# A change to a kernel

A Trainium2 kernel in raw Bass. Each change is traced through the code before it is run; then its result is given, and at the end why.

## The inputs

From the reference program:

~~~python
D_MODEL = 2048
BATCH = 1
SEQ = 512
DEPTH = 1
DEC_BATCH = 8
DEC_SEQ = 8
PAST_LEN = 4096
PAGE_SIZE = 128
HEAD_DIM = 128
N_Q_HEADS = 8
N_KV_HEADS = 2
ATTN_W = N_Q_HEADS * HEAD_DIM
KV_W = N_KV_HEADS * HEAD_DIM
LRU_W = D_MODEL // 2
N_LRU_BLOCKS = 8
LRU_BLOCK = LRU_W // N_LRU_BLOCKS
CONV_W = 4
LRU_C = 8.0
MIX_W = ATTN_W + LRU_W
IN_W = ATTN_W + 2 * KV_W + 2 * LRU_W
D_FF = 4 * D_MODEL
WINDOW = 128
ATTN_BLOCK = WINDOW
N_BUCKETS = 32
MAX_DISTANCE = 128
N_META = 16
EPS = 1e-6
kernel_name = "hymba_griffin_swa_sink_hybrid_step"
_drawn_inputs = setup_inputs
def setup_inputs(seed: int = 0) -> dict:
    key = jax.random.key(seed)
    ks = jax.random.split(key, 32)
    f32 = jnp.float32
    def nrm(k, shape, scale):
        return jax.random.normal(k, shape, f32) * scale
    kv_buf = min(WINDOW, PAST_LEN)
    u = jax.random.uniform(ks[15], (DEPTH, LRU_W), f32, 0.9, 0.999)
    a0 = u ** (1.0 / LRU_C)
    lru_lambda = jnp.log(a0) - jnp.log1p(-a0)
    return {
        "x_prompt": nrm(ks[0], (BATCH, SEQ, D_MODEL), 1.0),
        "x_sample": nrm(ks[1], (DEC_BATCH, DEC_SEQ, D_MODEL), 1.0),
        "cache_k_win": nrm(ks[2], (DEPTH, DEC_BATCH, kv_buf, N_KV_HEADS, HEAD_DIM), 1.0),
        "cache_v_win": nrm(ks[3], (DEPTH, DEC_BATCH, kv_buf, N_KV_HEADS, HEAD_DIM), 1.0),
        "state_conv": nrm(ks[4], (DEPTH, DEC_BATCH, CONV_W - 1, LRU_W), 1.0),
        "state_lru": nrm(ks[5], (DEPTH, DEC_BATCH, LRU_W), 0.5),
        "meta_tokens": nrm(ks[6], (N_META, D_MODEL), 1.0),
        "norm_mix_g": 1.0 + nrm(ks[7], (DEPTH, D_MODEL), 0.02),
        "w_in": nrm(ks[8], (DEPTH, D_MODEL, IN_W), D_MODEL ** -0.5),
        "conv_w": nrm(ks[9], (DEPTH, CONV_W, LRU_W), CONV_W ** -0.5),
        "conv_b": nrm(ks[10], (DEPTH, LRU_W), 0.01),
        "w_gate_a": nrm(ks[11], (DEPTH, N_LRU_BLOCKS, LRU_BLOCK, LRU_BLOCK), LRU_BLOCK ** -0.5),
        "b_gate_a": nrm(ks[12], (DEPTH, LRU_W), 0.01),
        "w_gate_x": nrm(ks[13], (DEPTH, N_LRU_BLOCKS, LRU_BLOCK, LRU_BLOCK), LRU_BLOCK ** -0.5),
        "b_gate_x": nrm(ks[14], (DEPTH, LRU_W), 0.01),
        "lru_lambda": lru_lambda,
        "attn_sinks": nrm(ks[16], (DEPTH, N_Q_HEADS), 1.0),
        "rel_bias": nrm(ks[17], (N_BUCKETS, N_Q_HEADS), 0.5),
        "attn_out_g": 1.0 + nrm(ks[18], (DEPTH, ATTN_W), 0.02),
        "rec_out_g": 1.0 + nrm(ks[19], (DEPTH, LRU_W), 0.02),
        "w_out": nrm(ks[20], (DEPTH, MIX_W, D_MODEL), MIX_W ** -0.5),
        "norm_mlp_g": 1.0 + nrm(ks[21], (DEPTH, D_MODEL), 0.02),
        "w_up": nrm(ks[22], (DEPTH, D_MODEL, D_FF), D_MODEL ** -0.5),
        "w_down": nrm(ks[23], (DEPTH, D_FF, D_MODEL), D_FF ** -0.5),
        "final_norm_g": 1.0 + nrm(ks[24], (D_MODEL,), 0.02),
    }
def setup_inputs(seed=0):
    import zlib
    import numpy as np
    out = dict(_drawn_inputs(seed))
    spreads = {}
    factors = {'b_gate_a': 24.069,
     'b_gate_x': 8.0,
     'attn_sinks': 8.0,
     'attn_out_g': 72.186,
     'rec_out_g': 68.452,
     'norm_mlp_g': 13.315,
     'final_norm_g': 22.616}
    for name, (base, spread) in spreads.items():
        noise = np.random.default_rng([zlib.crc32(name.encode()), seed]).standard_normal(out[name].shape)
        drawn = base * np.exp(spread * noise) if base else spread * noise
        out[name] = __import__('jax').numpy.asarray(drawn.astype(out[name].dtype))
    for name, factor in factors.items():
        out[name] = (out[name] * factor).astype(out[name].dtype)
    return out
~~~

## The kernel

This version passes the check below. Parts that the changes do not touch are left out, as marked.

~~~python
from contextlib import ExitStack
import numpy as np
import concourse.bass as bass
from concourse import mybir
F32 = mybir.dt.float32
F32R = mybir.dt.float32r
ALU = mybir.AluOpType
ACT = mybir.ActivationFunctionType
AX = mybir.AxisListType
P = 128
D_MODEL = 2048
SEQ = 512
META = 16
DEC_B = 8
DEC_T = 8
HEADS = 8
KV = 2
GQ = HEADS // KV
WINDOW = 128
LRU_W = 1024
NB = LRU_W // P
# ... lines 22 to 24 left out
BUCKETS = 32
EPS = 1e-6
TP = META + SEQ
TS = DEC_B * DEC_T
T = TP + TS
HALF = T // 2
TA = T - META
HA = TA // 2
KT = D_MODEL // P
BANK = 512
SEQ_S = HIST + DEC_T
CONV_IN = HIST + TP + DEC_B * SEQ_S
LT = CONV_IN - HIST
LH = LT // 2
S0 = TP + HIST
SLAB_K = 8
SLAB = SLAB_K * P
RING = 4
RAW = 2
SLABS_REC = 2 * NB * 2
SLABS_QKV = (HEADS + 2 * KV) * 2
SLABS_IN = SLABS_REC + SLABS_QKV
SLABS_OUT = KT * 2
FC = 8
CHUNKS = D_FF // P // FC
SLABS_CHUNK = FC * 2 + KT
S_OUT = SLABS_IN
S_MLP = SLABS_IN + SLABS_OUT
SLABS = S_MLP + CHUNKS * SLABS_CHUNK
# ... lines 54 to 59 stand in the diff
GELU_C = float(np.sqrt(2.0 / np.pi))
GELU_K = 0.044715 ** 0.5
_COLS = [("g_mix", KT), ("conv_w", CONV_W * NB), ("conv_b", NB), ("b_a", NB), ("b_x", NB), ("lam", NB),
         ("g_att", HEADS), ("g_rec", NB), ("g_mlp", KT), ("g_fin", KT), ("sink_p", HEADS), ("sink_s", KV),
# ... lines 64 to 69 left out
NPAR = _at
# ... lines 71 to 75 left out
        return 0, META + P, [(0, META, 0), (1, P, META)]
    return META + (i - 1) * P, 2 * P, [(i, P, 0), (i + 1, P, P)]
class Steps:
    def __init__(self, eng, sem):
# ... lines 80 to 89 stand in the diff
    gy_dram = nc.dram_tensor("gy_dram", [HEADS, P, GY], F32, kind="Internal")
    base = (nc.sbuf_base + 31) // 32 * 32
    TILE = T * 4
    top = [base]
# ... lines 94 to 99 left out
    def small(name, shape, dt=F32):
        return sb(name, shape, dt, region(4 * int(np.prod(shape))))
# ... lines 102 to 104 left out
    act_hi = sb("act_hi", [KT, T], F32R, reg_a)
    act_lo = sb("act_lo", [KT, T], F32R, reg_a + KT * TILE)
    w_raw = small("w_raw", [RAW, SLAB])
    w_hi = small("w_hi", [RING, SLAB_K, P], F32R)
    w_lo = small("w_lo", [RING, SLAB_K, P], F32R)
    par = small("par", [NPAR])
    con = small("con", [2, P])
    gate_w = small("gate_w", [2, P])
    rb = small("rb", [T])
    acc = small("acc", [T])
    sq = small("sq", [2, T])
    conv_out = small("conv_out", [NB, 9, HIST])
    lru_out = small("lru_out", [NB, 1 + DEC_B])
# ... lines 118 to 127 stand in the diff
    x_raw = sb("x_raw", [KT, T], F32, reg_x)
    h_res = sb("h_res", [KT, T], F32, reg_x)
    xp = sb("xp", [CONV_IN], F32, reg_x)
    LB = (CONV_IN * 4 + 31) // 32 * 32
# ... lines 132 to 155 left out
    oneh = sb("oneh", [GY], F32, reg_h + NB * TILE)
    relb = sb("relb", [HEADS], F32, reg_h + NB * TILE + 4 * GY)
    gym = sb("gym", [GY], F32, reg_h + NB * TILE + 4 * GY + 32)
    gy = sb("gy", [GY], F32, reg_h + NB * TILE + 8 * GY + 32)
    ps = ctx.enter_context(nc.psum_tensor("ps", [P, 8, BANK], F32))
    def sem(name):
        return ctx.enter_context(nc.semaphore(name))
    raw_landed = [sem(f"raw_landed{i}") for i in range(RAW)]
    x_landed = [sem(f"x_landed{i}") for i in range(8)]
    h_landed = [sem(f"h_landed{i}") for i in range(4)]
    par_landed = sem("par_landed")
    con_landed = sem("con_landed")
    rel_landed = sem("rel_landed")
    gate_landed = sem("gate_landed")
# ... lines 170 to 172 left out
    hi_ready = sem("hi_ready")
    lo_ready = sem("lo_ready")
    slab_used = sem("slab_used")
    group_out = sem("group_out")
    xhi_ready = sem("xhi_ready")
    xlo_ready = sem("xlo_ready")
    x_squared = sem("x_squared")
# ... lines 180 to 185 stand in the diff
    sp_exp = sem("sp_exp")
    sp_ready = sem("sp_ready")
    hist_ready = sem("hist_ready")
    pads_ready = sem("pads_ready")
# ... lines 190 to 197 left out
    tanh_x = sem("tanh_x")
# ... lines 199 to 202 left out
    rec_added = sem("rec_added")
    rec_scaled = sem("rec_scaled")
    vt_ready = sem("vt_ready")
    v_copied = sem("v_copied")
# ... lines 207 to 218 left out
    h_added = sem("h_added")
# ... lines 220 to 223 left out
    stored = sem("stored")
    dve_step = sem("dve_step")
    act_step = sem("act_step")
    pool_step = sem("pool_step")
    def col(name, i=0, n=1):
        a = COL[name][0]
        return par[:, a + i:a + i + n]
    def dcol(name, i):
        return par[:, bass.ds(i + COL[name][0], 1)]
    def acc_pair(b, width=HA):
        return ps[:, 2 * b:2 * b + 2, 0:width]
    def live(buf, k=None):
        return halves(buf[:, META:T] if k is None else buf[:, k, META:T])
# ... lines 237 to 248 left out
    def halves(ap):
        return ap.rearrange("p (h n) -> p h n", h=2)
    block = ctx.enter_context(nc.Block())
    @block.sync
    def _(sp):
        def raw_load(i, slot, wait):
            if wait:
                sp.wait_ge(hi_ready, i * RAW + (slot - 1))
                sp.wait_ge(lo_ready, i * RAW + (slot - 1))
# ... lines 258 to 278 stand in the diff
            sp.wait_ge(y_ready, m + 1)
            sp.dma_start(y_t[m], h_res[:, m, META:T]).then_inc(stored, 16)
# ... lines 281 to 315 stand in the diff
        def gates(n):
            pe.wait_ge(conv_ready, n + 1)
            pe.wait_ge(gate_landed, (n + 1) * 16)
            for gi in range(2):
                for half in range(2):
# ... lines 321 to 338 stand in the diff
        with pe.Fori(0, KV) as j:
            group(j * 2 + 2 * NB, j * 4 + SLABS_REC, 0, 0, act_hi, act_lo, meta=True)
            group(j * 2 + 2 * NB + 1, j * 4 + SLABS_REC + 2, 2, 1, act_hi, act_lo, meta=True)
# ... lines 342 to 348 stand in the diff
                nc.tensor.transpose(ps[:, 4 + i // 4, (i % 4) * P:(i % 4 + 1) * P],
                                    kv[:, KV + g, META + b * P:META + (b + 1) * P], ident)
        for g in range(KV):
            nc.tensor.transpose(ps[0:META, 6, g * P:(g + 1) * P], kv[:, KV + g, 0:META], ident)
# ... lines 353 to 359 stand in the diff
            kind, i, g = UNITS[u]
            b0 = 4 + 2 * (u % 2)
            if u >= 2:
                pe.wait_ge(exp_ready, u - 1)
            if kind == "prompt":
                k0, nk, _ = keys_of(i)
                for h in range(GQ):
                    ins = nc.tensor.matmul(ps[:, b0 + h // 2, (h % 2) * 2 * P:(h % 2) * 2 * P + nk],
                                           q[:, g * GQ + h, META + i * P:META + (i + 1) * P], kv[:, g, k0:k0 + nk],
                                           start=True, stop=True)
            else:
                nc.tensor.matmul(ps[:, b0, P:P + TS], q_s[:, g, i * P:(i + 1) * P], kv[:, g, TP:T],
                                 start=True, stop=True)
                for b in range(4):
                    ins = nc.tensor.matmul(ps[32 * b:32 * b + 32, b0, 0:P],
# ... lines 375 to 425 left out
            pe.wait_ge(xhi_ready, KT + 8 + k + 1)
            pe.wait_ge(xlo_ready, KT + 8 + k + 1)
        pe.wait_ge(pt_copied, NU)
        slab(S_OUT, 0, 0, act_hi, act_lo, 8, True, False, rec_ready_k)
# ... lines 430 to 436 stand in the diff
            for b in range(2):
                pe.wait_ge(group_out, j * 2 + G_OUT + b - 1)
                slab(j * 4 + S_OUT + 2 * b, 2 * b, b, act_hi, act_lo, 8, True, False)
                slab(j * 4 + S_OUT + 2 * b + 1, 2 * b + 1, b, act_hi, act_lo, 0, False, True)
# ... lines 441 to 451 stand in the diff
                pe.wait_ge(group_out, g + b - 1)
# ... lines 453 to 459 stand in the diff
            down_four(g1, s1, lambda k: pe.wait_ge(hid_ready, c * FC + k + 1))
            with pe.Fori(1, KT // 4) as m:
                down_four(g1 + m * 4, s1 + m * 4)
        chunk(0, True)
        with pe.Fori(1, CHUNKS) as c:
# ... lines 465 to 470 stand in the diff
        def w_high(s, slot, free=True):
            act.wait_ge(raw_landed[slot % RAW], s * 8 + (16 - 8 * (slot % RAW)))
            if free:
# ... lines 474 to 504 stand in the diff
            act.wait_ge(group_out, n * 2 + 1)
            act.wait_ge(hist_ready, n + 1)
            nc.scalar.activation(xc[:, :], xp[:, 0:LT], ACT.Identity, bias=dcol("conv_b", n),
                                 scale=dcol("conv_w", n)).then_inc(tap0_ready, 1)
        def square_rec(n):
            act.wait_ge(rec_ready, n + 1)
            act.wait_ge(rec_added, n)
# ... lines 512 to 517 left out
        def gates(n):
            act.wait_ge(gates_ready, n + 1)
            nc.scalar.activation(t_a[:, :].rearrange("p (h n) -> p h n", h=2), ps[:, 4:6, 0:LH], ACT.Tanh,
                                 bias=half_b[:, 0, bass.ds(n, 1)], scale=0.5).then_inc(tanh_a, 1)
            nc.scalar.activation(t_x[:, :].rearrange("p (h n) -> p h n", h=2), ps[:, 6:8, 0:LH], ACT.Tanh,
                                 bias=half_b[:, 1, bass.ds(n, 1)], scale=0.5).then_inc(tanh_x, 1)
            act.wait_ge(tanh_a, n + 1)
            nc.scalar.activation(t_a[:, :], t_a[:, :], ACT.Tanh, bias=sp2[:, bass.ds(n, 1)],
                                 scale=sp2[:, bass.ds(n, 1)]).then_inc(tau_ready, 1)
            act.wait_ge(tau_ready, n + 1)
            nc.scalar.activation(t_s[:, :], t_a[:, :], ACT.Sqrt).then_inc(sqrt_ready, 1)
        with act.Fori(0, NB) as n:
# ... lines 530 to 538 left out
            high(7)
            gates(n)
            act.dma_start(gate_w[:, :, :], w_gates[n + 1]).then_inc(gate_landed, 16)
            square_rec(n)
# ... lines 543 to 550 stand in the diff
        nc.scalar.activation(v_tok[0:META, 0, :, :], ps[0:META, 6, 0:KV * P].rearrange("p (g d) -> p g d", g=KV),
# ... lines 552 to 557 stand in the diff
        act.dma_start(lru_o, lru_out[:, :, :]).then_inc(stored, 16)
        act.dma_start(kv_t, kv[:, :, TP - WINDOW:T]).then_inc(stored, 16)
# ... lines 560 to 566 stand in the diff
                    act.dma_start(bias_s[32 * b:32 * b + 32, i, g, 0:P],
                                  bass.AP(gy_dram, g * GQ * P * GY + P - 1, [[P * GY, GQ], [GY - 1, DEC_T], [1, P]]))\
                        .then_inc(bias_landed, 16)
                    act.dma_start(bias_s[32 * b:32 * b + 32, i, g, P + DEC_T * (4 * i + b):P + DEC_T * (4 * i + b + 1)],
# ... lines 571 to 579 left out
        def exps(u):
            kind, i, g = UNITS[u]
            act.wait_ge(negmax_ready, u + 1)
            if kind == "prompt":
                nk = keys_of(i)[1]
                nc.scalar.activation(stat[:, u % 2, 4, :], stat[:, u % 2, 2, :], ACT.Exp).then_inc(act_step, 1)
                for h in range(GQ):
                    ins = nc.scalar.activation(probs[:, u % 2, h, 0:nk], probs[:, u % 2, h, 0:nk], ACT.Exp,
                                               bias=stat[:, u % 2, 1, h:h + 1], accum_out=stat[:, u % 2, 3, h:h + 1])
# ... lines 589 to 620 left out
        act.wait_ge(o_ready, NU)
        act.wait_ge(negmax_ready, NU)
        act.wait_ge(stored, 16 * 5)
# ... lines 624 to 630 stand in the diff
        def high_and_square(j):
            for b in range(2):
                w_high(j * 4 + S_OUT + 4 + 2 * b, 2 * b)
                w_high(j * 4 + S_OUT + 4 + 2 * b + 1, 2 * b + 1)
                act.wait_ge(group_out, j * 2 + G_OUT + b + 1)
                if isinstance(j, int) and j == 0:
                    nc.scalar.activation(sq[:, b, META:T], h_res[:, b, META:T], ACT.Square).then_inc(h_squared, 1)
                else:
                    act.wait_ge(h_added, j * 2 + b - 1)
                    nc.scalar.activation(sq[:, b, META:T], live_at(h_f, j * 2 + b), ACT.Square)\
                        .then_inc(h_squared, 1)
        high_and_square(0)
        with act.Fori(1, KT // 2) as j:
# ... lines 644 to 650 stand in the diff
        def chunk(c, last):
            s = c * SLABS_CHUNK + S_MLP
            with act.Fori(0, FC // 2) as f:
# ... lines 654 to 661 left out
            else:
                for m in range(KT):
                    if m + 4 < KT:
                        w_high(SLABS - KT + m + 4, m % 4)
                    act.wait_ge(group_out, G_MLP + CHUNKS * G_CHUNK - KT + m + 1)
                    act.wait_ge(h_added, KT + m - 1)
                    nc.scalar.activation(sq[:, m % 2, META:T], h_res[:, m, META:T], ACT.Square).then_inc(h_squared, 1)
# ... lines 669 to 675 stand in the diff
        def w_low(s, slot, free=True):
            pool.wait_ge(raw_landed[slot % RAW], s * 8 + (16 - 8 * (slot % RAW)))
            pool.wait_ge(hi_ready, s + 1)
            if free:
# ... lines 680 to 695 stand in the diff
        nc.gpsimd.tensor_copy(sample(xp, S0)[:, :, 0:HIST],
                              par[:, a:a + DEC_B * HIST].rearrange("p (b t) -> p b t", b=DEC_B)).then_inc(hist_ready, 1)
        def kept(n):
# ... lines 699 to 703 left out
        def add_rec(n, first):
# ... lines 705 to 708 left out
            else:
                pool.wait_ge(rec_added, n)
                nc.gpsimd.tensor_tensor(acc[:, META:T], acc[:, META:T], sq[:, 0, META:T], ALU.add).then_inc(rec_added, 1)
        def rec_block(n, first):
            for i in (4, 5):
                w_low(n * 4 + i, i % RING)
            kept(n)
            history(n + 1)
# ... lines 717 to 722 stand in the diff
        with pool.Fori(SLABS_REC // 4, SLABS_REC // 4 + KV) as j:
            for i in range(4):
                w_low(j * 4 + 4 + i, i)
        pool.wait_ge(rec_ready, NB)
        pool.memset(bias_s[:, :, :, :], MASKED).then_inc(pads_ready, 1)
        with pool.Fori(SLABS_REC // 4 + KV, SLABS_IN // 4) as j:
            for i in range(4):
                w_low(j * 4 + 4 + i, i)
        pool.wait_ge(group_out, G_OUT)
        for g in range(KV):
# ... lines 733 to 739 stand in the diff
                pool.wait_ge(xhi_ready, KT + u + 1)
                nc.gpsimd.tensor_tensor(act_lo[:, 8 + u, META:T], rec[:, u, META:T], act_hi[:, 8 + u, META:T].bitcast(F32),
                                        ALU.subtract).then_inc(xlo_ready, 1)
            kind, i, g = UNITS[u]
            pool.wait_ge(o_copied, u + 1)
            if kind == "prompt":
                c0, n = META + i * P, P
            else:
                c0, n = TP + 32 * i, 32
# ... lines 749 to 775 left out
        for m in range(KT):
# ... lines 777 to 779 left out
            if m == 0:
                pool.wait_ge(sums_ready, 4)
                nc.gpsimd.tensor_copy(acc[:, META:T], sq[:, 0, META:T]).then_inc(h_added, 1)
            else:
                pool.wait_ge(h_added, KT + m)
                nc.gpsimd.tensor_tensor(acc[:, META:T], acc[:, META:T], sq[:, m % 2, META:T], ALU.add).then_inc(h_added, 1)
    @block.vector
# ... lines 787 to 827 stand in the diff
            step.loop(n * STEPS_REC + first_base)
            dve.wait_ge(slab_used, n * 4 + 2)
            dve.wait_ge(hist_ready, n + 1)
            v.tensor_tensor(xp[:, HIST:HIST + HALF], ps[:, 0, 0:HALF], rb[:, 0:HALF], ALU.mult).then_inc(dve_step, 1)
            v.tensor_tensor(xp[:, HIST + HALF:HIST + TP], ps[:, 1, 0:TP - HALF], rb[:, HALF:TP], ALU.mult)\
                .then_inc(dve_step, 1)
# ... lines 834 to 839 left out
            for j in range(1, CONV_W):
                ins = v.scalar_tensor_tensor(xc[:, :], xp[:, j:j + LT], dcol("conv_w", n + j * NB), xc[:, :],
# ... lines 842 to 879 left out
        step.base, step.k = first_base + NB * STEPS_REC, 0
        with dve.Fori(0, KV) as j:
            for b in range(2):
# ... lines 883 to 889 stand in the diff
        with dve.Fori(0, HEADS // 2) as j:
            for b in range(2):
                dve.wait_ge(slab_used, j * 4 + SLABS_REC + 4 * KV + 2 * b + 2)
                v.tensor_tensor(halves(live_at(q_f, j * 2 + b)), acc_pair(b), live(rb), ALU.mult).then_inc(group_out, 1)
# ... lines 894 to 896 left out
        def front(u):
# ... lines 898 to 903 left out
            st = stat[:, u % 2]
            if kind == "prompt":
                off = 2 * P - nk
                s_in = ps[:, b0:b0 + 2, :].rearrange("p c (h n) -> p (c h) n", h=2)[:, :, 0:nk]
                bias, sink = bias_p[:, g * GQ:(g + 1) * GQ, off:off + nk], col("sink_p", g * GQ, GQ)
                dst = probs[:, u % 2, :, 0:nk]
# ... lines 910 to 932 left out
        def out(u):
# ... lines 934 to 938 left out
            else:
                c0 = TP + 32 * i
# ... lines 941 to 943 left out
        for u in range(NU + 2):
            if u < NU:
                front(u)
            if 1 <= u <= NU:
                norm(u - 1)
            if u >= 2:
# ... lines 950 to 956 stand in the diff
                v.scalar_tensor_tensor(q[:, k + 1, META:T], q[:, k + 1, META:T], col("g_att", k + 1), rn[:, META:T], ALU.mult, ALU.mult)\
                    .then_inc(att_scaled, 1)
            dve.wait_ge(att_scaled, k + 1)
            dve.wait_ge(xhi_ready, KT + NB + k + 1)
            v.tensor_tensor(act_lo[:, k, META:T], q[:, k, META:T], act_hi[:, k, META:T].bitcast(F32), ALU.subtract).then_inc(xlo_ready, 1)
# ... lines 962 to 966 left out
        with dve.Fori(1, KT // 2) as j:
            for b in range(2):
                dve.wait_ge(slab_used, j * 4 + S_OUT + 2 * b + 2)
                tile = halves(live_at(h_f, j * 2 + b))
                v.tensor_tensor(tile, acc_pair(b), tile, ALU.add).then_inc(group_out, 1)
        for k in range(KT):
# ... lines 973 to 979 stand in the diff
                    dve.wait_ge(slab_used, c * SLABS_CHUNK + f * 4 + (S_MLP + 2 * b + 2))
                    v.scalar_tensor_tensor(live(mlp_a), acc_pair(b), 0.0, live(rb), ALU.max, ALU.mult)\
                        .then_inc(group_out, 1)
                    dve.wait_ge(square_ready, c * FC + f * 2 + b + 1)
                    hi, lo = live_at(hid_hi_f, f * 2 + b), live_at(hid_lo_f, f * 2 + b)
                    v.tensor_copy(hi, mlp_b[:, META:T]).then_inc(hid_split, 1)
                    dve.wait_ge(hid_split, c * FC + f * 2 + b + 1)
                    v.tensor_tensor(lo, mlp_b[:, META:T], hi.bitcast(F32), ALU.subtract).then_inc(hid_ready, 1)
            with dve.Fori(0, KT // 2) as m:
                for b in range(2):
                    dve.wait_ge(slab_used, c * SLABS_CHUNK + m * 2 + (S_MLP + 2 * FC + b + 1))
                    tile = halves(live_at(h_f, m * 2 + b))
# ... lines 992 to 998 stand in the diff
    return ctx
def _rel_bucket(n):
    exact = BUCKETS // 2
# ... lines 1002 to 1009 left out
def kernel(x_prompt, x_sample, cache_k_win, cache_v_win, state_conv, state_lru, meta_tokens, norm_mix_g, w_in, conv_w,
# ... lines 1011 to 1014 left out
    A = np.asarray
# ... lines 1016 to 1019 left out
    def slab_rows(t, ks, m):
        return t[ks, m].transpose(1, 0, 2).reshape(1, P, SLAB)
    w_i, w_o, w_u, w_d = (tiles(A(w)[0]) for w in (w_in, w_out, w_up, w_down))
    n_att = HEADS + 2 * KV
    lo8, hi8 = list(range(8)), list(range(8, 16))
# ... lines 1025 to 1031 stand in the diff
        slabs += [slab_rows(w_o, hi8, m), slab_rows(w_o, lo8, m)]
    for ch in range(CHUNKS):
        for f in range(FC):
            slabs += [slab_rows(w_u, lo8, ch * FC + f), slab_rows(w_u, hi8, ch * FC + f)]
# ... lines 1036 to 1051 left out
    parts = {"g_mix": per_channel(norm_mix_g), "conv_w": per_channel(A(conv_w)[0]), "conv_b": per_channel(conv_b),
# ... lines 1053 to 1056 left out
    params = c(np.concatenate([parts[n] for n, _ in _COLS], axis=1))
# ... lines 1058 to 1066 left out
    w_gates = c(np.concatenate([gw, gw[:1]]))
# ... lines 1068 to 1086 left out
    kp, ks = windows(kvw[:, :KV])
# ... lines 1088 to 1094 left out
~~~

## The check

Each version is built for the chip and then run in the instruction-level simulator with its race detector on. The run must end, and the outputs must be finite and agree with the reference within bounds. A version can fail by a data race, a semaphore race, a deadlock, NaN or inf, wrong values, a read of memory that it has not written, or a refusal by the build. The simulator fills memory that was never written with NaN and refuses most reads of bytes that still belong to an earlier tile.

## Change 1, to the kernel above

~~~diff
--- before.py
+++ after.py
@@ -54,6 +54,8 @@
 G_OUT = 2 * NB + HEADS + 2 * KV
 G_MLP = G_OUT + KT
 G_CHUNK = FC + KT
+X_POOL = 5
+NBLK = 5
 SCALE = 128 ** -0.5
 MASKED = -1e30
 GY = 384
@@ -80,10 +82,12 @@
         self.eng, self.sem, self.base, self.k = eng, sem, 0, 0
     def loop(self, base):
         self.base, self.k = base, 0
+    def wait(self):
+        self.eng.wait_ge(self.sem, self.base + self.k)
     def __call__(self, ins):
         self.k += 1
         ins.then_inc(self.sem, 1)
-        self.eng.wait_ge(self.sem, self.base + self.k)
+        self.wait()
 def hymba_layer(nc, weights, x_t, params, consts, rel_bias, onehot, gy_mask, w_gates, cache_kt, cache_v,
                 cache_k_rows, cache_v_rows, y_t, kv_t, conv_o, lru_o, keep_k, keep_v):
     ctx = ExitStack()
@@ -118,10 +122,11 @@
     sp2 = small("sp2", [NB])
     spt = small("spt", [4, NB])
     half_b = small("half_b", [2, NB])
-    eps_t = small("eps_t", [1])
     mlp_a = small("mlp_a", [T])
     mlp_b = small("mlp_b", [T])
     rn = mlp_a
+    diag = mlp_b
+    nrm = small("nrm", [4, NBLK])
     stat = small("stat", [2, 6, GQ])
     assert top[0] <= nc.sbuf_usable_end, top[0] - nc.sbuf_usable_end
     ident, ones = con[:, 0, :], con[:, 1, :]
@@ -180,6 +185,11 @@
     x_added = sem("x_added")
     sums_ready = sem("sums_ready")
     root_ready = sem("root_ready")
+    var_ready = sem("var_ready")
+    diag_ready = sem("diag_ready")
+    spread_ready = sem("spread_ready")
+    x_pool_summed = sem("x_pool_summed")
+    sp_atanh = sem("sp_atanh")
     rb_ready = sem("rb_ready")
     gy_ps_ready = sem("gy_ps_ready")
     gy_ready = sem("gy_ready")
@@ -258,21 +268,25 @@
             sp.dma_start(w_raw[:, slot, :], weights_v[i, slot]).then_inc(raw_landed[slot], 16)
         weights_v = weights.rearrange("(i j) p n -> i j p n", j=RAW)
         x_v = x_t.rearrange("(k p) t -> p k t", p=P)
-        sp.dma_start(x_raw[:, 0:2, :], x_v[:, 0:2, :]).then_inc(x_landed[0], 16)
+        def x_load(i):
+            sp.dma_start(x_raw[:, 2 * i:2 * i + 2, :], x_v[:, 2 * i:2 * i + 2, :]).then_inc(x_landed[i], 16)
+        sp.dma_start(par[:, :], params).then_inc(par_landed, 16)
         raw_load(0, 0, False)
-        sp.dma_start(par[:, :], params).then_inc(par_landed, 16)
+        x_load(0)
+        raw_load(0, 1, False)
+        for i in range(1, 5):
+            x_load(i)
         sp.dma_start(con[:, :, :], consts).then_inc(con_landed, 16)
-        for i in range(1, 8):
-            sp.dma_start(x_raw[:, 2 * i:2 * i + 2, :], x_v[:, 2 * i:2 * i + 2, :]).then_inc(x_landed[i], 16)
-            if i == 1:
-                raw_load(0, 1, False)
-        sp.dma_start(gate_w[:, :, :], w_gates[0]).then_inc(gate_landed, 16)
+        raw_load(1, 0, True)
+        x_load(5)
+        raw_load(1, 1, True)
+        x_load(6)
+        x_load(7)
         sp.dma_start(oneh[0:BUCKETS, :], onehot).then_inc(rel_landed, 16)
         sp.dma_start(relb[0:BUCKETS, :], rel_bias).then_inc(rel_landed, 16)
         sp.dma_start(gym[0:HEADS, :], gy_mask).then_inc(rel_landed, 16)
-        sp.dma_start(keep_k, cache_k_rows).then_inc(stored, 16)
-        sp.dma_start(keep_v, cache_v_rows).then_inc(stored, 16)
-        with sp.Fori(1, SLABS // RAW) as i:
+        sp.dma_start(gate_w[:, :, :], w_gates[0]).then_inc(gate_landed, 16)
+        with sp.Fori(2, SLABS // RAW) as i:
             for j in range(RAW):
                 raw_load(i, j, True)
         for m in range(KT):
@@ -281,35 +295,42 @@
         sp.wait_ge(stored, 16 * (2 + KT + 3))
     @block.tensor
     def _(pe):
+        def products(slot, k, buf, hi, lo, kk, first, last, meta=False):
+            c0, width = (0, HALF) if meta else (META, HA)
+            wh, wl = w_hi[:, slot, k, :], w_lo[:, slot, k, :]
+            for part, (w, act) in enumerate(((wh, hi), (wh, lo), (wl, hi))):
+                for half in range(2):
+                    ins = nc.tensor.matmul(ps[:, 2 * buf + half, 0:width], w,
+                                           act[:, kk, c0 + half * width:c0 + (half + 1) * width],
+                                           start=first and part == 0, stop=last and part == 2)
+            return ins
         def slab(s, slot, buf, hi, lo, k0, first, last, ready=None, meta=False):
-            c0, width = (0, HALF) if meta else (META, HA)
             pe.wait_ge(hi_ready, s + 1)
             pe.wait_ge(lo_ready, s + 1)
             for k in range(SLAB_K):
                 if ready is not None:
                     ready(k)
-                wh, wl = w_hi[:, slot, k, :], w_lo[:, slot, k, :]
-                for part, (w, act) in enumerate(((wh, hi), (wh, lo), (wl, hi))):
-                    for half in range(2):
-                        st = first and k == 0 and part == 0
-                        en = last and k == SLAB_K - 1 and part == 2
-                        ins = nc.tensor.matmul(ps[:, 2 * buf + half, 0:width], w,
-                                               act[:, k0 + k, c0 + half * width:c0 + (half + 1) * width],
-                                               start=st, stop=en)
-                if k == SLAB_K - 1:
-                    ins.then_inc(slab_used, 1)
+                ins = products(slot, k, buf, hi, lo, k0 + k, first and k == 0, last and k == SLAB_K - 1, meta)
+            ins.then_inc(slab_used, 1)
         def group(g, s, slot, buf, hi, lo, ready=None, wait=True, meta=False):
             if wait:
                 pe.wait_ge(group_out, g - 1)
             slab(s, slot, buf, hi, lo, 0, True, False, ready, meta)
             slab(s + 1, slot + 1, buf, hi, lo, 8, False, True, None if ready is None else (lambda k: ready(8 + k)), meta)
-        def token_sums(src, meta=False, bank=4):
-            c0, width = (0, HALF) if meta else (META, HA)
-            for half in range(2):
-                ins = nc.tensor.matmul(ps[:, bank + half, 0:width], ones,
-                                       src[:, c0 + half * width:c0 + (half + 1) * width],
-                                       start=True, stop=True)
+        def token_sums(*parts, meta=False):
+            c0 = 0 if meta else META
+            for t in range(NBLK):
+                c = c0 + t * P if t < NBLK - 1 else T - P
+                for j, part in enumerate(parts):
+                    ins = nc.tensor.matmul(ps[:, 7, BANK - 8 + t:BANK - 7 + t], part[:, c:c + P], ones[:, 0:1],
+                                           start=j == 0, stop=j == len(parts) - 1)
             ins.then_inc(sums_ready, 1)
+        def spread(n, meta=False):
+            rest = T - (0 if meta else META) - BANK
+            pe.wait_ge(diag_ready, n + 1)
+            nc.tensor.matmul(ps[:, 5, :], ones, diag[:, 0:BANK], start=True, stop=True)
+            nc.tensor.matmul(ps[:, 6, 0:rest], ones, diag[:, BANK:BANK + rest], start=True, stop=True)\
+                .then_inc(spread_ready, 1)
         def xready(k):
             pe.wait_ge(xhi_ready, k + 1)
             pe.wait_ge(xlo_ready, k + 1)
@@ -321,18 +342,34 @@
                     ins = nc.tensor.matmul(ps[:, 4 + 2 * gi + half, 0:LH], gate_w[:, gi, :],
                                            xc[:, half * LH:(half + 1) * LH], start=True, stop=True)
             ins.then_inc(gates_ready, 1)
-        group(0, 0, 0, 0, act_hi, act_lo, ready=xready, wait=False, meta=True)
-        group(1, 2, 2, 1, act_hi, act_lo, wait=False)
-        pe.wait_ge(con_landed, 16)
-        pe.wait_ge(x_added, KT)
-        token_sums(acc, meta=True)
+        for k in range(KT):
+            xready(k)
+            if k == KT - 2:
+                pe.wait_ge(con_landed, 16)
+                pe.wait_ge(x_added, KT - X_POOL)
+                pe.wait_ge(x_pool_summed, X_POOL)
+                token_sums(acc, mlp_a, meta=True)
+            for b in range(2):
+                s = k // SLAB_K * 2 + b
+                if k % SLAB_K == 0:
+                    pe.wait_ge(hi_ready, s + 1)
+                    pe.wait_ge(lo_ready, s + 1)
+                ins = products(s, k % SLAB_K, b, act_hi, act_lo, k, k == 0, k == KT - 1, b == 0)
+                if k % SLAB_K == SLAB_K - 1:
+                    ins.then_inc(slab_used, 1)
         pe.wait_ge(rel_landed, 48)
-        nc.tensor.matmul(ps[0:HEADS, 6, 0:GY], relb[0:BUCKETS, :], oneh[0:BUCKETS, :],
+        nc.tensor.matmul(ps[0:HEADS, 4, 0:GY], relb[0:BUCKETS, :], oneh[0:BUCKETS, :],
                          start=True, stop=True).then_inc(gy_ps_ready, 1)
+        spread(0, meta=True)
+        pe.wait_ge(group_out, 1)
+        slab(4, 0, 0, act_hi, act_lo, 0, True, False, meta=True)
         pe.wait_ge(rb_ready, 1)
         pe.wait_ge(gy_ready, 1)
         gates(0)
-        with pe.Fori(1, NB) as n:
+        slab(5, 1, 0, act_hi, act_lo, 8, False, True, meta=True)
+        group(3, 6, 2, 1, act_hi, act_lo)
+        gates(1)
+        with pe.Fori(2, NB) as n:
             group(n * 2, n * 4, 0, 0, act_hi, act_lo, meta=True)
             group(n * 2 + 1, n * 4 + 2, 2, 1, act_hi, act_lo)
             gates(n)
@@ -342,7 +379,7 @@
         pe.wait_ge(rec_added, NB)
         token_sums(acc)
         pe.wait_ge(group_out, 2 * NB + 2 * KV)
-        pe.wait_ge(root_ready, 2)
+        pe.wait_ge(tanh_x, NB)
         for b in range(SEQ // P):
             for g in range(KV):
                 i = b * KV + g
@@ -353,7 +390,14 @@
         for g in range(KV):
             ins = nc.tensor.transpose(ps[0:TS, 7, g * P:(g + 1) * P], kv[:, KV + g, TP:T], ident)
         ins.then_inc(vt_ready, 1)
-        with pe.Fori(KV, KV + HEADS // 2) as j:
+        g0, s0 = 2 * NB + 2 * KV, SLABS_REC + 4 * KV
+        pe.wait_ge(group_out, g0 - 1)
+        slab(s0, 0, 0, act_hi, act_lo, 0, True, False)
+        pe.wait_ge(v_copied, 3)
+        spread(1)
+        slab(s0 + 1, 1, 0, act_hi, act_lo, 8, False, True)
+        group(g0 + 1, s0 + 2, 2, 1, act_hi, act_lo)
+        with pe.Fori(KV + 1, KV + HEADS // 2) as j:
             group(j * 2 + 2 * NB, j * 4 + SLABS_REC, 0, 0, act_hi, act_lo)
             group(j * 2 + 2 * NB + 1, j * 4 + SLABS_REC + 2, 2, 1, act_hi, act_lo)
         def scores(u):
@@ -430,7 +474,7 @@
         pe.wait_ge(o_added, NU)
         token_sums(acc)
         pe.wait_ge(o_copied, NU)
-        slab(S_OUT + 1, 1, 1, act_hi, act_lo, 8, True, False)
+        slab(S_OUT + 1, 1, 1, act_hi, act_lo, 8, True, False, lambda k: spread(2) if k == 4 else None)
         slab(S_OUT + 2, 2, 0, act_hi, act_lo, 0, False, True, att_ready_k)
         slab(S_OUT + 3, 3, 1, act_hi, act_lo, 0, False, True)
         with pe.Fori(1, KT // 2) as j:
@@ -441,11 +485,8 @@
         def hready(k):
             pe.wait_ge(xhi_ready, 2 * KT + k + 1)
             pe.wait_ge(xlo_ready, 2 * KT + k + 1)
-        def up_pair(g, s, first=False):
-            group(g, s, 0, 0, act_hi, act_lo, ready=hready if first else None)
-            if first:
-                pe.wait_ge(h_added, KT)
-                token_sums(acc)
+        def up_pair(g, s):
+            group(g, s, 0, 0, act_hi, act_lo)
             group(g + 1, s + 2, 2, 1, act_hi, act_lo)
         def down_four(g, s, ready=None):
             for b in range(4):
@@ -453,7 +494,13 @@
                 slab(s + b, b, b % 2, hid_hi, hid_lo, 0, True, True, ready if b == 0 else None)
         def chunk(c, first):
             if first:
-                up_pair(G_MLP, S_MLP, True)
+                group(G_MLP, S_MLP, 0, 0, act_hi, act_lo, ready=hready)
+                pe.wait_ge(h_added, KT)
+                token_sums(acc)
+                pe.wait_ge(group_out, G_MLP)
+                slab(S_MLP + 2, 2, 1, act_hi, act_lo, 0, True, False)
+                spread(3)
+                slab(S_MLP + 3, 3, 1, act_hi, act_lo, 8, False, True)
             with pe.Fori(1 if first else 0, FC // 2) as f:
                 up_pair(c * G_CHUNK + f * 2 + G_MLP, c * SLABS_CHUNK + f * 4 + S_MLP)
             g1, s1 = c * G_CHUNK + (G_MLP + FC), c * SLABS_CHUNK + (S_MLP + 2 * FC)
@@ -465,6 +512,7 @@
             chunk(c, False)
         pe.wait_ge(h_added, 2 * KT)
         token_sums(acc)
+        spread(4)
     @block.scalar
     def _(act):
         step = Steps(act, act_step)
@@ -474,31 +522,25 @@
                 act.wait_ge(slab_used, s - (RING - 1))
             nc.scalar.activation(w_hi[:, slot, :, :], w_raw[:, slot % RAW, :].rearrange("p (k n) -> p k n", k=SLAB_K),
                                  ACT.Copy).then_inc(hi_ready, 1)
-        def root(n, width, dst, meta=False):
-            act.wait_ge(sums_ready, n + 1)
-            nc.scalar.activation(halves(dst[:, :]) if meta else live(dst), ps[:, 4:6, 0:HALF if meta else HA], ACT.Sqrt, bias=eps_t[:, :],
-                                 scale=1.0 / width).then_inc(root_ready, 1)
-        act.wait_ge(par_landed, 16)
+        def root(n):
+            act.wait_ge(var_ready, n + 1)
+            nc.scalar.activation(nrm[:, 0, :], nrm[:, 1, :], ACT.Sqrt).then_inc(root_ready, 1)
+        act.wait_ge(sp_exp, 1)
+        nc.scalar.activation(spt[:, 1, :], spt[:, 0, :], ACT.Exp).then_inc(sp_exp, 1)
+        w_high(0, 0, False)
         for k in range(KT):
             if k % 2 == 0:
                 act.wait_ge(x_landed[k // 2], 16)
             nc.scalar.activation(act_hi[:, k, :], x_raw[:, k, :], ACT.Copy, scale=col("g_mix", k))\
                 .then_inc(xhi_ready, 1)
-            if k == 0:
-                w_high(0, 0, False)
-            if k == 4:
-                w_high(1, 1, False)
-            if k == 12:
-                w_high(2, 2, False)
-        for k in range(KT):
-            if k >= 2:
-                act.wait_ge(x_added, k - 1)
-            nc.scalar.activation(sq[:, k % 2, :], x_raw[:, k, :], ACT.Square).then_inc(x_squared, 1)
-        act.wait_ge(sp_exp, 1)
-        nc.scalar.activation(spt[:, 1, :], spt[:, 0, :], ACT.Exp).then_inc(sp_exp, 1)
-        w_high(3, 3, False)
-        act.wait_ge(pads_ready, 1)
-        root(0, D_MODEL, rb, True)
+            if k in (0, 6, 9):
+                w_high({0: 1, 6: 2, 9: 3}[k], {0: 1, 6: 2, 9: 3}[k], False)
+            if k >= X_POOL:
+                j = k - X_POOL
+                if j >= 2:
+                    act.wait_ge(x_added, j - 1)
+                nc.scalar.activation(sq[:, j % 2, :], x_raw[:, k, :], ACT.Square).then_inc(x_squared, 1)
+        root(0)
         act.wait_ge(gy_ready, 1)
         act.dma_start(gy_dram.ap(), gy[0:HEADS, :].rearrange("h (o y) -> h o y", o=1).to_broadcast([HEADS, P, GY])).then_inc(gy_stored, 16)
         def tap0(n):
@@ -543,8 +585,7 @@
         with act.Fori(SLABS_REC // 4, SLABS_REC // 4 + KV) as j:
             for i in range(4):
                 w_high(j * 4 + 4 + i, i)
-        act.wait_ge(rec_added, NB)
-        root(1, LRU_W, rn)
+        root(1)
         act.wait_ge(vt_ready, 1)
         nc.scalar.activation(v_tok[:, 1:5, :, :].rearrange("p b g d -> p (b g d)").rearrange("p (c n) -> p c n", c=2),
                              ps[:, 4:6, :], ACT.Copy).then_inc(v_copied, 1)
@@ -552,6 +593,8 @@
                              ACT.Copy).then_inc(v_copied, 1)
         nc.scalar.activation(v_tok[0:TS, 5, :, :], ps[0:TS, 7, 0:KV * P].rearrange("p (g d) -> p g d", g=KV),
                              ACT.Copy).then_inc(v_copied, 1)
+        act.dma_start(keep_k, cache_k_rows).then_inc(stored, 16)
+        act.dma_start(keep_v, cache_v_rows).then_inc(stored, 16)
         act.wait_ge(xr_kept, NB)
         act.dma_start(conv_o, conv_out[:, :, :, :]).then_inc(stored, 16)
         act.wait_ge(rec_ready, NB)
@@ -560,7 +603,7 @@
         act.wait_ge(gy_stored, 16)
         act.dma_start(bias_p[:, :, :], bass.AP(gy_dram, P - 1, [[GY - 1, P], [P * GY, HEADS], [1, 2 * P]]))\
             .then_inc(bias_landed, 16)
-        act.wait_ge(pads_ready, 2)
+        act.wait_ge(pads_ready, 1)
         for g in range(KV):
             for b in range(4):
                 for i in range(2):
@@ -624,7 +667,7 @@
         x_v = x_t.rearrange("(k p) t -> p k t", p=P)
         for i in range(4):
             act.dma_start(h_res[:, 4 * i:4 * i + 4, META:T], x_v[:, 4 * i:4 * i + 4, META:T]).then_inc(h_landed[i], 16)
-        root(2, LRU_W, rn)
+        root(2)
         for k in range(HEADS):
             act.wait_ge(att_scaled, k + 1)
             nc.scalar.activation(act_hi[:, k, META:T], q[:, k, META:T], ACT.Copy).then_inc(xhi_ready, 1)
@@ -644,7 +687,7 @@
             high_and_square(j)
         for k in range(KT):
             nc.scalar.activation(act_hi[:, k, META:T], h_res[:, k, META:T], ACT.Copy, scale=col("g_mlp", k)).then_inc(xhi_ready, 1)
-        root(3, D_MODEL, rb)
+        root(3)
         def square_hid(g):
             act.wait_ge(group_out, g + 1)
             nc.scalar.activation(mlp_b[:, META:T], mlp_a[:, META:T], ACT.Square).then_inc(square_ready, 1)
@@ -669,7 +712,7 @@
         with act.Fori(0, CHUNKS - 1) as c:
             chunk(c, False)
         chunk(CHUNKS - 1, True)
-        root(4, D_MODEL, rb)
+        root(4)
     @block.gpsimd
     def _(pool):
         step = Steps(pool, pool_step)
@@ -680,16 +723,39 @@
                 pool.wait_ge(slab_used, s - (RING - 1))
             nc.gpsimd.tensor_tensor(w_lo[:, slot, :, :], w_raw[:, slot % RAW, :].rearrange("p (k n) -> p k n", k=SLAB_K),
                                     w_hi[:, slot, :, :].bitcast(F32), ALU.subtract).then_inc(lo_ready, 1)
-        pool.memset(eps_t[:, :], EPS).then_inc(pads_ready, 1)
-        for s in range(4):
-            w_low(s, s, False)
+        pool.wait_ge(sp_atanh, 1)
+        g = nc.gpsimd
+        for d in (15, 13, 11, 9, 7, 5, 3, 1):
+            step(g.tensor_tensor(spt[:, 0, :], spt[:, 0, :], spt[:, 3, :], ALU.mult))
+            step(g.tensor_scalar(spt[:, 0, :], spt[:, 0, :], 1.0 / d, None, ALU.add))
+        step(g.tensor_tensor(spt[:, 0, :], spt[:, 0, :], spt[:, 1, :], ALU.mult))
+        step(g.tensor_scalar(spt[:, 0, :], spt[:, 0, :], 4.0, None, ALU.mult))
+        g.tensor_tensor(sp2[:, :], spt[:, 0, :], spt[:, 2, :], ALU.add).then_inc(sp_ready, 1)
+        def square_x(k):
+            if k % 2 == 0:
+                pool.wait_ge(x_landed[k // 2], 16)
+            if k == 0:
+                g.tensor_tensor(mlp_a[:, :], x_raw[:, k, :], x_raw[:, k, :], ALU.mult).then_inc(x_pool_summed, 1)
+            else:
+                pool.wait_ge(x_pool_summed, k)
+                step(g.tensor_tensor(mlp_b[:, :], x_raw[:, k, :], x_raw[:, k, :], ALU.mult))
+                g.tensor_tensor(mlp_a[:, :], mlp_a[:, :], mlp_b[:, :], ALU.add).then_inc(x_pool_summed, 1)
+        pool.wait_ge(lo_ready, 1)
+        w_low(1, 1, False)
+        square_x(0)
+        square_x(1)
+        w_low(2, 2, False)
+        w_low(3, 3, False)
+        for k in range(2, X_POOL):
+            square_x(k)
         def history(n):
             a = COL["hist"][0]
             nc.gpsimd.tensor_copy(sample(xp, S0)[:, :, 0:HIST],
                                   par[:, bass.ds(n * (DEC_B * HIST) + a, DEC_B * HIST)].rearrange(
                                       "p (b t) -> p b t", b=DEC_B)).then_inc(hist_ready, 1)
         pool.wait_ge(par_landed, 16)
-        pool.wait_ge(x_squared, KT)
+        pool.wait_ge(x_squared, KT - X_POOL)
+        pool.wait_ge(x_pool_summed, X_POOL)
         pool.wait_ge(xlo_ready, KT)
         step(nc.gpsimd.memset(xp[:, 0:HIST], 0.0))
         a = COL["hist"][0]
@@ -717,6 +783,8 @@
             for i in (6, 7):
                 w_low(n * 4 + i, i % RING)
             add_rec(n, first)
+        step.loop(step.k)
+        pool_base = step.base
         rec_block(0, True)
         with pool.Fori(1, NB) as n:
             rec_block(n, False)
@@ -733,7 +801,7 @@
             nc.gpsimd.tensor_copy(
                 q_s[:, g, :].rearrange("p (b h t) -> p b h t", b=DEC_B, h=GQ),
                 q[:, g * GQ:(g + 1) * GQ, TP:T].rearrange("p h (b t) -> p b h t", b=DEC_B)).then_inc(qs_ready, 1)
-        step.loop(step.k + NB)
+        step.loop(pool_base + NB)
         pool.wait_ge(sums_ready, 2)
         for u in range(NU):
             if u < NB:
@@ -787,41 +855,63 @@
     def _(dve):
         step = Steps(dve, dve_step)
         v = nc.vector
-        def rsqrt(n, dst, c0=META):
+        def rsqrt(n, width, dst, meta=False):
+            c0 = 0 if meta else META
+            rest = T - c0 - BANK
+            var, r, a = nrm[:, 1, :], nrm[:, 2, :], nrm[:, 3, :]
+            dve.wait_ge(sums_ready, n + 1)
+            v.tensor_scalar(var, ps[:, 7, BANK - 8:BANK - 8 + NBLK], 1.0 / width, EPS, ALU.mult, ALU.add)\
+                .then_inc(var_ready, 1)
+            dve.wait_ge(var_ready, n + 1)
             dve.wait_ge(root_ready, n + 1)
-            v.reciprocal(dst[:, c0:T], dst[:, c0:T]).then_inc(rb_ready, 1)
+            step(v.reciprocal(r, nrm[:, 0, :]))
+            step(v.scalar_tensor_tensor(a, var, -0.5, r, ALU.mult, ALU.mult))
+            step(v.tensor_tensor(a, a, r, ALU.mult))
+            step(v.scalar_tensor_tensor(r, a, 1.5, r, ALU.add, ALU.mult))
+            v.tensor_tensor(diag[:, BANK:BANK + rest], ident[:, P - rest:P], r[:, NBLK - 1:NBLK].to_broadcast([P, rest]),
+                            ALU.mult).then_inc(dve_step, 1)
+            step.k += 1
+            v.tensor_tensor(diag[:, 0:BANK].rearrange("p (b n) -> p b n", n=P),
+                            ident.rearrange("p (o n) -> p o n", o=1).to_broadcast([P, NBLK - 1, P]),
+                            r[:, 0:NBLK - 1].rearrange("p (b o) -> p b o", o=1).to_broadcast([P, NBLK - 1, P]),
+                            ALU.mult).then_inc(diag_ready, 1)
+            dve.wait_ge(spread_ready, n + 1)
+            v.tensor_copy(dst[:, c0 + BANK:T], ps[:, 6, 0:rest]).then_inc(dve_step, 1)
+            step.k += 1
+            v.tensor_copy(dst[:, c0:c0 + BANK], ps[:, 5, :]).then_inc(rb_ready, 1)
+            step.wait()
             dve.wait_ge(rb_ready, n + 1)
         dve.wait_ge(par_landed, 16)
+        step(v.tensor_scalar(spt[:, 2, :], col("lam", 0, NB), -1.0, None, ALU.mult))
+        v.tensor_tensor(spt[:, 0, :], col("lam", 0, NB), spt[:, 2, :], ALU.min).then_inc(sp_exp, 1)
+        v.tensor_scalar(half_b[:, 0, :], col("b_a", 0, NB), 0.5, None, ALU.mult).then_inc(dve_step, 1)
+        v.tensor_scalar(half_b[:, 1, :], col("b_x", 0, NB), 0.5, None, ALU.mult).then_inc(dve_step, 1)
+        step.k += 2
+        dve.wait_ge(sp_exp, 2)
+        step(v.tensor_scalar(spt[:, 3, :], spt[:, 1, :], 2.0, None, ALU.add))
+        step(v.reciprocal(spt[:, 3, :], spt[:, 3, :]))
+        step(v.memset(spt[:, 0, :], 1.0 / 17.0))
+        step(v.tensor_scalar(spt[:, 2, :], spt[:, 2, :], 0.0, 2.0, ALU.max, ALU.mult))
+        step(v.tensor_tensor(spt[:, 1, :], spt[:, 1, :], spt[:, 3, :], ALU.mult))
+        v.tensor_tensor(spt[:, 3, :], spt[:, 1, :], spt[:, 1, :], ALU.mult).then_inc(sp_atanh, 1)
+        dve.wait_ge(hi_ready, 1)
+        v.tensor_tensor(w_lo[:, 0, :, :], w_raw[:, 0, :].rearrange("p (k n) -> p k n", k=SLAB_K),
+                        w_hi[:, 0, :, :].bitcast(F32), ALU.subtract).then_inc(lo_ready, 1)
         for k in range(KT):
             dve.wait_ge(xhi_ready, k + 1)
             v.scalar_tensor_tensor(act_lo[:, k, :], x_raw[:, k, :], col("g_mix", k), act_hi[:, k, :].bitcast(F32),
                                    ALU.mult, ALU.subtract).then_inc(xlo_ready, 1)
-        for k in range(KT):
-            dve.wait_ge(x_squared, k + 1)
-            if k == 0:
+            j = k - X_POOL
+            if j >= 0:
+                dve.wait_ge(x_squared, j + 1)
+            if j == 0:
                 v.tensor_copy(acc[:, :], sq[:, 0, :]).then_inc(x_added, 1)
-            else:
-                dve.wait_ge(x_added, k)
-                v.tensor_tensor(acc[:, :], acc[:, :], sq[:, k % 2, :], ALU.add).then_inc(x_added, 1)
-        step(v.tensor_scalar(spt[:, 2, :], col("lam", 0, NB), -1.0, None, ALU.mult))
-        v.tensor_tensor(spt[:, 0, :], col("lam", 0, NB), spt[:, 2, :], ALU.min).then_inc(sp_exp, 1)
-        dve.wait_ge(sp_exp, 2)
-        step(v.tensor_scalar(spt[:, 3, :], spt[:, 1, :], 2.0, None, ALU.add))
-        step(v.reciprocal(spt[:, 3, :], spt[:, 3, :]))
-        step(v.tensor_tensor(spt[:, 1, :], spt[:, 1, :], spt[:, 3, :], ALU.mult))
-        step(v.tensor_tensor(spt[:, 3, :], spt[:, 1, :], spt[:, 1, :], ALU.mult))
-        step(v.memset(spt[:, 0, :], 1.0 / 17.0))
-        for d in (15, 13, 11, 9, 7, 5, 3, 1):
-            step(v.tensor_tensor(spt[:, 0, :], spt[:, 0, :], spt[:, 3, :], ALU.mult))
-            step(v.tensor_scalar(spt[:, 0, :], spt[:, 0, :], 1.0 / d, None, ALU.add))
-        step(v.tensor_tensor(spt[:, 0, :], spt[:, 0, :], spt[:, 1, :], ALU.mult))
-        step(v.tensor_scalar(spt[:, 2, :], spt[:, 2, :], 0.0, 2.0, ALU.max, ALU.mult))
-        step(v.scalar_tensor_tensor(sp2[:, :], spt[:, 0, :], 4.0, spt[:, 2, :], ALU.mult, ALU.add))
-        step(v.tensor_scalar(half_b[:, 0, :], col("b_a", 0, NB), 0.5, None, ALU.mult))
-        v.tensor_scalar(half_b[:, 1, :], col("b_x", 0, NB), 0.5, None, ALU.mult).then_inc(sp_ready, 1)
-        rsqrt(0, rb, 0)
+            elif j > 0:
+                dve.wait_ge(x_added, j)
+                v.tensor_tensor(acc[:, :], acc[:, :], sq[:, j % 2, :], ALU.add).then_inc(x_added, 1)
+        rsqrt(0, D_MODEL, rb, True)
         dve.wait_ge(gy_ps_ready, 1)
-        v.tensor_tensor(gy[0:HEADS, :], ps[0:HEADS, 6, 0:GY], gym[0:HEADS, :], ALU.add).then_inc(gy_ready, 1)
+        v.tensor_tensor(gy[0:HEADS, :], ps[0:HEADS, 4, 0:GY], gym[0:HEADS, :], ALU.add).then_inc(gy_ready, 1)
         STEPS_REC = 18
         first_base = step.k
         def rec_block(n):
@@ -883,7 +973,7 @@
                 dve.wait_ge(slab_used, j * 4 + SLABS_REC + 2 * b + 2)
                 v.tensor_tensor(halves(kv_f[:, bass.ds((j * 2 + b) * T, T)]), acc_pair(b, HALF),
                                 halves(rb[:, :]), ALU.mult).then_inc(group_out, 1)
-        rsqrt(1, rn)
+        rsqrt(1, LRU_W, rn)
         with dve.Fori(0, NB) as n:
             tile = live_at(rec_f, n)
             v.scalar_tensor_tensor(tile, tile, dcol("g_rec", n), rn[:, META:T], ALU.mult, ALU.mult).then_inc(rec_scaled, 1)
@@ -950,7 +1040,7 @@
                 if u == 2 + NU_PROMPT:
                     dve.wait_ge(qs_ready, KV)
                 out(u - 2)
-        rsqrt(2, rn)
+        rsqrt(2, LRU_W, rn)
         v.scalar_tensor_tensor(q[:, 0, META:T], q[:, 0, META:T], col("g_att", 0), rn[:, META:T], ALU.mult, ALU.mult).then_inc(att_scaled, 1)
         for k in range(HEADS):
             if k + 1 < HEADS:
@@ -973,7 +1063,7 @@
             dve.wait_ge(xhi_ready, 2 * KT + k + 1)
             v.scalar_tensor_tensor(act_lo[:, k, META:T], h_res[:, k, META:T], col("g_mlp", k), act_hi[:, k, META:T].bitcast(F32),
                                    ALU.mult, ALU.subtract).then_inc(xlo_ready, 1)
-        rsqrt(3, rb)
+        rsqrt(3, D_MODEL, rb)
         def chunk(c):
             with dve.Fori(0, FC // 2) as f:
                 for b in range(2):
@@ -992,7 +1082,7 @@
                     v.tensor_tensor(tile, acc_pair(b), tile, ALU.add).then_inc(group_out, 1)
         with dve.Fori(0, CHUNKS) as c:
             chunk(c)
-        rsqrt(4, rb)
+        rsqrt(4, D_MODEL, rb)
         for k in range(KT):
             v.scalar_tensor_tensor(h_res[:, k, META:T], h_res[:, k, META:T], col("g_fin", k), rb[:, META:T], ALU.mult, ALU.mult)\
                 .then_inc(y_ready, 1)
@@ -1025,7 +1115,8 @@
     slabs = []
     order = [m for n in range(NB) for m in (n_att + n, n_att + NB + n)]
     order += list(range(HEADS, n_att)) + list(range(HEADS))
-    for m in order:
+    slabs += [slab_rows(w_i, ks, m) for ks in (lo8, hi8) for m in order[:2]]
+    for m in order[2:]:
         slabs += [slab_rows(w_i, lo8, m), slab_rows(w_i, hi8, m)]
     slabs += [slab_rows(w_o, hi8, 0), slab_rows(w_o, hi8, 1), slab_rows(w_o, lo8, 0), slab_rows(w_o, lo8, 1)]
     for m in range(2, KT):
~~~

### Trace

1. Hunks in order.
 - Constants `X_POOL = 5`, `NBLK = 5`; `Steps.wait` is split out.
 - `eps_t` goes; `diag = mlp_b` and `nrm` [4, 5] arrive; five semaphores are added.
 - SP: load order changes, with slabs 2 and 3 loaded by `raw_load(1, 0/1, True)`.
 - PE: `products` is factored out. `token_sums` writes bank 7, columns 504..508. `spread` writes banks 5 and 6. Groups 0 and 1 interleave, gy moves to bank 4, slabs 4 and 40 move earlier, and `tanh_x` replaces the `root_ready` wait.
 - ACT: `root` acts on `nrm`, squares cover only k>=5, and keep_k/keep_v DMAs move here. `pads_ready` drops to 1.
 - Pool: the softplus series, squares of k<5, and `pool_base`.
 - DVE: new `rsqrt`, and slab 0's low part.
 - Host: the first four slabs are reordered.

2. Token geometry. T = 16+512+64 = 592. With meta, blocks start at 0, 128, 256, 384 and 464; rest = 80. `ident[:, P-rest:P]` takes columns 48..127, and 464+48 = 512, so `diag[:, 512:592]` holds tokens 512..591. Without meta the starts are 16, 144, 272, 400 and 464; rest = 64, and 464+64 = 528 = META+512. `spread` multiplies by all ones, so each column gives the one nonzero value in every partition. The indices agree.

3. Written bits. Each block's `start=j == 0` clears bank 7's bits, not its data. With two parts the j=1 matmul follows its own j=0 directly, so it adds. The open groups at k=14 live in banks 0..3. Intact.

4. Arithmetic. `var` = sum/width + EPS, r = 1/sqrt(var), a = -0.5·var·r·r, r = (a+1.5)·r. That is one Newton step, and each dependent link uses `step`. Softplus: spt0·spt1, then ·4, then +spt2, the old expression. `spt[:,2]`, `[:,1]` and `[:,0]` are waited before `sp_atanh`, and row 3 carries the increment itself. `half_b` is covered because later `step` waits count its two increments (`step.k += 2`).

5. Can startup deadlock? ACT waits sp_exp 1, which DVE gives after par. DVE waits sp_exp 2, gives sp_atanh, waits hi_ready 1 and gives lo_ready 1. SP's `raw_load(1,0)` needs hi/lo 1; `raw_load(1,1)` needs hi/lo 2. ACT reaches hi 2 after k=0; Pool reaches lo 2 after its series. ACT at k=9 wants slab 3, which depends on nothing later in ACT. Pool's `w_low(3)` waits hi_ready 4 from there. x_load 6 and 7 follow on SP. No cycle closes. lo_ready 1 can come only from DVE, since Pool holds at `pool.wait_ge(lo_ready, 1)`.

6. Square chain: j = 0..10 gives x_added 11 = KT-5. `sq[j%2]` is rewritten after x_added j-1, so j-2 was consumed. Pool's `mlp_b` is rewritten only after x_pool_summed k. PE demands 11 and 5 before reading `acc` and `mlp_a`. DVE's later `diag` write waits sums_ready, which follows those. xp over x_raw waits x_squared 11, x_pool_summed 5 and xlo_ready 16, covering every reader.

7. Interleaved groups. s = k//8*2+b gives slabs 0,1 (low) then 2,3 (high), and the host emits lo m0, lo m1, hi m0, hi m1. These match. But group 0 now ends at slab_used 3, while DVE waits `n * 4 + 2` = 2. Does it read banks 0 and 1 early? DVE first passes `dve.wait_ge(spread_ready, n + 1)`, and that matmul is issued after all of k=15. The Trainium skill's TensorE page says matmuls complete in program order, so the banks are finished.

8. PE after that: gy in bank 4, spread in 5 and 6, slab 4 after group_out 1, then gates(0) into 4..7 after rb_ready, gy_ready and conv_ready. DVE's bank 6 copy precedes rb_ready in its FIFO queue. Slab 4 needs hi/lo 5; the printed tail of the ACT loop has `high(7)` before `gates(n)`. Whether high(4) comes earlier stands in an omitted line, but numbering order implies it. gates(1) stays after groups 2 and 3.

9. Second norm. `token_sums(acc)` fills bank 7, DVE reads it in `rsqrt(1)`, and PE waits group_out 20 and tanh_x 8, then transposes into 4, 5, 6 and `ps[0:TS, 7, g*P...]`. What orders DVE's read of columns 504..508 before that bank 7 write? No var_ready wait is printed on PE. Bytes are disjoint (columns 0..255). The PSUM page makes same bank and quadrant a hazard if simultaneous. DVE's read comes straight after its last kv copy or after sums_ready, whereas PE has ten fp32 transposes before bank 7. An overlap in time looks unlikely, though it is not excluded by a semaphore. This remains an open risk.

10. spread(1): it waits v_copied 3, so banks 5 and 6 are drained by ACT. ACT's root(1) needs var_ready 2, which needs only sums 2. Slabs 40..43 are converted by ACT in the loop j=8,9 before root(1). Group g0+1 waits group_out 20, already met at DVE's kv end; later groups need DVE past rsqrt(1). Scores reuse banks 4 and 5 only after q exists, behind rsqrt(1). No stall.

11. spread(2) sits at k==4 of S_OUT+1, with banks 2,3 open and 5,6 separate. spread(3) waits diag_ready 4 while DVE is in rsqrt(3), before any MLP group_out; `pe.wait_ge(group_out, G_MLP)` is already met. S_MLP..+3 were converted by j=7 of `high_and_square`. `mlp_b` is rewritten by ACT only after a DVE group_out that follows spread_ready 4. spread(4) comes last.

12. Counters. stored: keep_k, keep_v, conv, lru, kv = 5, as `16 * 5` asks. pads_ready has one increment left and its printed wait asks 1. DVE: first_base takes step.k with base 0.

13. Pool's step: 18 (series) + 4 (squares) + 1 (memset) = 23, then `step.loop(step.k)`, and later `pool_base + NB` = 31. The body of `kept` is omitted. If it waits on a constant base of n+1, that wait would pass early; if it only increments, all is right. The printed total is consistent with one increment per block.

14. Is a later instruction's increment enough for `diag[:, 512:]`, written one instruction before diag_ready? VectorE is strict FIFO, and the PE page says likewise for matmuls. `exps` in the passing code also increments `exp_ready` only on its last instruction. Operands: GpSimd touches only SBUF, and each DVE instruction here has at most one PSUM input. SBUF growth is about 64 bytes.

15. Weighing: values, counts and cycles hold. Two soft spots remain: the unguarded bank 7 overlap at rsqrt(1), possible only if judged by bank, and the unseen Pool step base; either would show as a data race. The riskiest new access that closes is DVE's early read of banks 0 and 1, closed by the spread_ready wait. The forecast is a pass, with a race as the main alternative.

Verdict before the run: it passes the check (chance of passing: 66 in 100).

### Result

The version failed with a data race.

~~~text
PsumBankConflict: PSUM bank conflict (core 0): PE WRITE(ps) and the earlier DVE READ(ps) both use PSUM bank 7, partitions 0-31, and nothing orders them: the earlier instruction is DVE instruction #237 and engine PE is only synchronized with DVE instructions through #236.
Prior Instruction I-5697 : DVE TensorScalarPtr wait:S[sums_ready]>=2 out=[dt.float32@nrm_67_set+5:[[20, 128], [1, 5]]] in=[dt.float32@ps_set+4088:[[4096, 128], [1, 5]], 0.0009765625, 0.000001] op0=AluOpType.mult reverse0=False op1=AluOpType.add reverse1=False apply_transpose=False is_tensor_scalar_addr=False is_scalar_tensor_tensor=False is_tensor_tensor_scan=False negate_second_output=False  update:S[var_ready]++1
Current Instruction I-1124 :  PE Matmult out=[dt.float32@ps_set+3584:[[4096, 64], [1, 128]]] in=[dt.float32@con_55_set:[[256, 128], [1, 128]], dt.float32@kv_80_set+1712:[[2368, 128], [1, 64]]] start_tensor_calc=True stop_tensor_calc=True is_transpose=True tile_size=(128, 64) tile_position=(0, 0) 
~~~

## Trying a fix

Step 9 found this: DVE #237 is `rsqrt(1)`'s `var` read (+4088, columns 504..508), I-1124 the `ps[0:TS, 7, ...]` transpose, and PE knows DVE only through #236. PE must wait for that read: `var_ready` 2. Printed later bank 7 writes already follow later DVE work.

~~~diff
--- before.py
+++ after.py
@@ -388,4 +388,5 @@
         for g in range(KV):
             nc.tensor.transpose(ps[0:META, 6, g * P:(g + 1) * P], kv[:, KV + g, 0:META], ident)
+        pe.wait_ge(var_ready, 2)
         for g in range(KV):
             ins = nc.tensor.transpose(ps[0:TS, 7, g * P:(g + 1) * P], kv[:, KV + g, TP:T], ident)
~~~

The increment to `var_ready` 2 sits on the reading instruction itself, so both bank 7 transposes now follow it. No cycle: that read needs only `sums_ready` 2 and the kv groups, all issued by PE earlier. No count or space changes. The run had reached the second norm, so the recurrent blocks look sound. What remains is a later bank conflict around `spread(2)` or `token_sums` in the attention part, whose lines are partly left out. Chance of passing: 82 in 100.

The patched version passed the check.

The pass confirms that one wait orders the bank 7 transposes behind the norm's read; the patched version was not run on a chip. It cures the fault: the two sample transposes, and with them what follows in PE's queue, now wait for that read. The later bank 7 writes need no edit, since `spread(1)` already waits for `diag_ready` 2, which follows the read.

## Why change 1 failed

Two engines that use one PSUM bank and quadrant need a semaphore order, whichever columns they touch. Before the change the sums lay in banks 4 and 5, ACT read them, and `pe.wait_ge(root_ready, 2)` ordered the transposes behind that read.

The PSUM page says an overlap raises `PSUM_COLLISION`, even on disjoint columns. Whether the two would meet on a chip is not run.

The trace in hindsight. Step 9 reached the exact pair and saw that no `var_ready` wait stands on PE. It then left the finding as an open risk, because ten transposes run first and an overlap "looks unlikely". Step 15 kept it as a soft spot, "possible only if judged by bank", and forecast a pass.

The assumption was that elapsed time could stand in for an order. The stated check runs a race detector and fails a version for a data race. The PSUM page, which step 9 itself cited, says to guard by bank × quadrant and not by address.

Counting would have settled it: `group_out` reaches 20 at the last kv `tensor_tensor`, in front of `rsqrt(1, LRU_W, rn)`, and `tanh_x` reaches 8 in ACT's last recurrent block, in front of `root(1)` and its wait for `var_ready` 2, so neither wait covers the read.

The second soft spot, Pool's step base, was no failure in this check: the patched version leaves it unchanged and passes. The count of ten transposes holds: eight prompt and two meta. Step 1 errs in one detail that played no part in the failure: slab 40 does not move earlier, it still follows the sample transposes directly.

To carry over. When a change moves a PSUM result to another bank or to another reading engine, or replaces the wait that covered the old reader, check that the next access by another engine to the same bank and quadrant is ordered behind the new read, by a wait on a semaphore incremented by that read or by something ordered after it. Disjoint columns and intervening instructions are not an order.
